# A change to a kernel

A Trainium2 kernel in raw Bass. Each change is traced through the code before it is run; then its result is given, and at the end why.

## The inputs

From the reference program:

~~~python
D_MODEL = 1024
BATCH = 1
SEQ = 512
DEPTH = 2
CHUNK = 64
N_META = 16
HEAD_DIM = 64
N_Q_HEADS = D_MODEL // HEAD_DIM
N_KV_HEADS = N_Q_HEADS // 4
GROUP = N_Q_HEADS // N_KV_HEADS
WINDOW = 128
WINDOW_CHUNKS = WINDOW // CHUNK
CONV_CH = D_MODEL
CONV_K = 31
D_FF = ((8 * D_MODEL // 3 + 127) // 128) * 128
Q_W = N_Q_HEADS * HEAD_DIM
KV_W = N_KV_HEADS * HEAD_DIM
P_IN = 2 * CONV_CH + Q_W + 2 * KV_W + 2 * D_MODEL
EPS = 1e-6
NEG = -1e30
kernel_name = "hybrid_conformer_swa_sink_meta"
_drawn_inputs = setup_inputs
def setup_inputs(seed: int = 0) -> dict:
    key = jax.random.key(seed)
    ks = jax.random.split(key, 24)
    nrm = lambda k, shape, s: jax.random.normal(k, shape, jnp.float32) * s
    gain = lambda k, shape: 1.0 + nrm(k, shape, 0.05)
    return {
        "x": nrm(ks[0], (BATCH, SEQ, D_MODEL), 1.0),
        "meta_tokens": nrm(ks[1], (N_META, D_MODEL), 1.0),
        "ffn1_norm": gain(ks[2], (DEPTH, D_MODEL)),
        "ffn1_w_in": nrm(ks[3], (DEPTH, D_MODEL, 2 * D_FF), D_MODEL ** -0.5),
        "ffn1_w_out": nrm(ks[4], (DEPTH, D_FF, D_MODEL), D_FF ** -0.5),
        "mix_norm": gain(ks[5], (DEPTH, D_MODEL)),
        "w_in": nrm(ks[6], (DEPTH, D_MODEL, P_IN), D_MODEL ** -0.5),
        "gate_bias": nrm(ks[7], (DEPTH, 2 * D_MODEL), 0.02),
        "conv_w": nrm(ks[8], (DEPTH, CONV_K, CONV_CH), CONV_K ** -0.5),
        "conv_b": nrm(ks[9], (DEPTH, CONV_CH), 0.02),
        "conv_ln_g": gain(ks[10], (DEPTH, CONV_CH)),
        "conv_ln_b": nrm(ks[11], (DEPTH, CONV_CH), 0.02),
        "conv_w_out": nrm(ks[12], (DEPTH, CONV_CH, D_MODEL), CONV_CH ** -0.5),
        "q_norm": gain(ks[13], (DEPTH, HEAD_DIM)),
        "k_norm": gain(ks[14], (DEPTH, HEAD_DIM)),
        "attn_sinks": nrm(ks[15], (DEPTH, N_Q_HEADS), 0.5),
        "attn_w_out": nrm(ks[16], (DEPTH, Q_W, D_MODEL), Q_W ** -0.5),
        "w_out": nrm(ks[17], (DEPTH, D_MODEL, D_MODEL), D_MODEL ** -0.5),
        "ffn2_norm": gain(ks[18], (DEPTH, D_MODEL)),
        "ffn2_w_in": nrm(ks[19], (DEPTH, D_MODEL, 2 * D_FF), D_MODEL ** -0.5),
        "ffn2_w_out": nrm(ks[20], (DEPTH, D_FF, D_MODEL), D_FF ** -0.5),
    }
def setup_inputs(seed=0):
    import zlib
    import numpy as np
    out = dict(_drawn_inputs(seed))
    spreads = {}
    factors = {'gate_bias': 8.0,
     'conv_b': 3.191,
     'conv_ln_b': 6.589,
     'q_norm': 8.0,
     'k_norm': 8.0,
     'attn_sinks': 8.0}
    for name, (base, spread) in spreads.items():
        noise = np.random.default_rng([zlib.crc32(name.encode()), seed]).standard_normal(out[name].shape)
        drawn = base * np.exp(spread * noise) if base else spread * noise
        out[name] = __import__('jax').numpy.asarray(drawn.astype(out[name].dtype))
    for name, factor in factors.items():
        out[name] = (out[name] * factor).astype(out[name].dtype)
    return out
~~~

## The kernel

This version passes the check below. Parts that the changes do not touch are left out, as marked.

~~~python
from contextlib import ExitStack
import concourse.bass as bass
from concourse import mybir
F32, F32R = mybir.dt.float32, mybir.dt.float32r
ACT = mybir.ActivationFunctionType
ALU = mybir.AluOpType
AX = mybir.AxisListType
P = 128
DEPTH, D, SEQ, META = 2, 1024, 512, 16
CHUNK, HD, CONV_K = 64, 64, 31
FF = 2816
NT = META + SEQ
# ... lines 13 to 21 left out
NQ, NKV = D // HD, D // HD // 4
GROUPS = NKV
NCH = SEQ // CHUNK
PAD = CHUNK - META
WIN = 2 * CHUNK
NEG = -1e30
EPS = 1e-6
O_B, O_Q = D, 2 * D
O_K = O_Q + NQ * HD
O_V = O_K + NKV * HD
O_GA = O_V + NKV * HD
# ... lines 33 to 64 left out
NPOS = 1 + NCH
SB = 3
NBAT = NPOS // SB
WK = WIN + META
NS = 2 * SB * WK
PW = max(NS, 3 * NT // 2)
MB = 2 * META
MR = SB * MB
STRIP = 32
NSTRIP = P // STRIP
QW = 2 * P
Q_META = QW + 2 * HD
# ... lines 77 to 92 left out
def tok0(pos):
    return 0 if pos == 0 else META + CHUNK * (pos - 1)
def npos(pos):
    return META if pos == 0 else CHUNK
# ... lines 97 to 174 left out
def block_source(n):
# ... lines 176 to 181 left out
    if i == 2:
        return "w_in", ((O_K + HD * g, HD), (O_V + HD * g, HD))
    kind, j = FILL[g][i - 3]
    return "w_in", (({A: 0, B: O_B, GA: O_GA, GB: O_GB}[kind] + j * P, P),)
def build(nc, x, params, qk_gain, sinks, pairs, outs6, outs5, mixes, out):
    rows = lambda w: w.rearrange("l (k p) n -> p l k n", p=P)
    ctx = ExitStack()
    with ctx:
        def sb(name, shape, dt=F32, at=ctx):
            return at.enter_context(nc.sbuf_tensor(name, shape, dt))
        def sem(name):
            return ctx.enter_context(nc.semaphore(name))
# ... lines 194 to 208 left out
        ident, ones = sb("ident", [P, P]), sb("ones", [P, P])
# ... lines 210 to 212 left out
        qk = sb("qk", [HD, 4])
        gkq = sb("gkq", [HD, DEPTH])
        lgkq = sb("lgkq", [HD, 1])
# ... lines 216 to 234 left out
        kvp = sb("kvp", [P, PAD + NT], at=mix)
        kw = sb("kw", [P, META + NCH * WK], at=mix)
        qb = sb("qb", [P, NT, 2], at=mix)
        vw = sb("vw", [P, NCH, HD], at=mix)
        vz = sb("vz", [MR, SB, 2, HD], at=mix)
# ... lines 240 to 252 left out
        po = ctx.enter_context(nc.psum_tensor("po", [P, 4, 512], F32))
        pstat = ctx.enter_context(nc.psum_tensor("pstat", [P, 2, 512], F32))
        ptr = ctx.enter_context(nc.psum_tensor("ptr", [P, 512], F32))
        pov = ctx.enter_context(nc.psum_tensor("pov", [P, 512], F32))
        def score(i, h):
            return pstat[:, h, i * WK:(i + 1) * WK]
        scr = pstat[:, :, 0:SB * WK].rearrange("p h (i k) -> p h i k", k=WK)
        def s_win(i, h):
            a = i * WK + h * META
            return pstat[:, h, a:a + WIN]
        def s_meta(i, h):
            a = i * WK + (1 - h) * WIN
            return pstat[:, h, a:a + META]
        def drops(l, which):
            return l == LAST and which == 2
        def first(post):
            return META if post else 0
# ... lines 270 to 273 left out
        def cols(ap, post=False):
            if post:
                return ap[:, META:].rearrange("p (h n) -> p h n", h=1)
            return two(ap)
        def pieces(post):
            return [(0, META, SEQ)] if post else [(h, h * NH, NH) for h in range(2)]
# ... lines 280 to 288 left out
        def x_bank(j):
            _, c, i = chunk_of(j)
            n = CHUNKS[c][1] - CHUNKS[c][0]
            return (ptr, po[:, 2, :], po[:, 3, :])[(n - 1 - i) % 3][:, 0:of_pair(j)[1]]
# ... lines 293 to 359 left out
        krms_moved, kn_own = sem("krms_moved"), sem("kn_own")
        kn_dup = sem("kn_dup")
        tanh_done, u_ready = sem("tanh_done"), sem("u_ready")
        s_ready, mask_done, m_ready = sem("s_ready"), sem("mask_done"), sem("m_ready")
# ... lines 364 to 390 left out
        def _(sp):
# ... lines 392 to 434 left out
            for l in range(DEPTH):
                stage(2 * l)
                for g in range(GROUPS):
                    sp.wait_ge(kn_ready, l * GROUPS + g + 1)
                    sp.dma_start(kw[HD:P, :], kw[0:HD, :]).then_inc(kn_dup, 16)
# ... lines 440 to 448 left out
            for m in range(KD):
                sp.wait_ge(res_done, (STAGES * len(CHUNKS) - 1) * KD + m + 1)
                sp.dma_start(out[:, m, :], resid[:, m, META:]).then_inc(fin_out, 16)
            sp.wait_ge(fin_out, 16 * KD)
        @block.gpsimd
        def _(pool):
            nc.gpsimd.memset(eps64[:, :], HD * EPS).then_inc(const_done, 1)
            nc.gpsimd.memset(ident[:, :], 0.0).then_inc(const_done, 1)
# ... lines 457 to 459 left out
            nc.gpsimd.affine_select(out=ident[:, :], in_=ident[:, :], compare_op=ALU.not_equal, fill=1.0,
# ... lines 461 to 506 left out
        def _(act):
# ... lines 508 to 511 left out
            def neg(l, n):
# ... lines 513 to 515 left out
                if n in WHOLE:
                    act.wait_ge(cw_in[s], turn * 16)
                    func(mix_units(hi_units, n), mix_units(f32_units, n), ACT.Copy).then_inc(cw_hi, 1)
                    return
                act.wait_ge(w_hi[s], turn * 16)
                func(mix_units(lo_units, n), mix_units(hi_units, n).bitcast(F32), ACT.Copy, scale=-1.0)\
                    .then_inc(w_neg, 1)
            def base_hi(j, between=None):
# ... lines 524 to 527 left out
                func(hi, raw[:, j % 2, KP:3 * KP, :], ACT.Copy).then_inc(a_hi, 1)
# ... lines 529 to 533 left out
                func(units(lo_units, U_A[REGION[j]], 2), hi.bitcast(F32), ACT.Copy, scale=-1.0).then_inc(a_neg, 1)
            def base22_hi(j):
# ... lines 536 to 539 left out
                func(hi, raw[:, j % 2, 0:KP, :], ACT.Copy).then_inc(a22_hi, 1)
# ... lines 541 to 543 left out
                func(units(lo_units, U_A22[REGION[j]], 1), hi.bitcast(F32), ACT.Copy, scale=-1.0)\
                    .then_inc(a22_neg, 1)
            def sum_hi(j, part):
                act.wait_ge(s_sum, 4 * j + 2 * part + 2)
                u = (U_S12, U_S43)[part][REGION[j]]
                func(units(hi_units, u, 2), units(f32_units, u, 2), ACT.Copy).then_inc(s_hi, 1)
            def out_hi(s, c, m):
# ... lines 551 to 554 left out
                func(units(hi_units, u, 2)[:, 0:k, :], units(f32_units, u, 2)[:, 0:k, :], ACT.Copy).then_inc(ob_hi, 1)
            def copy_e1(j):
# ... lines 557 to 560 left out
                func(scratch(j)[4], x_bank(j), ACT.Copy).then_inc(e1_done, 1)
            def copy_e5(j):
                act.wait_ge(blk_used, USED["P5", j])
                act.wait_ge(c22_taken, j)
                func(scratch(j)[3], z_bank(j), ACT.Copy).then_inc(e5_done, 1)
            def copy_e6(j):
                act.wait_ge(blk_used, USED["P6", j])
                act.wait_ge(c11_taken, j + 1)
                func(scratch(j)[4], x_bank(j), ACT.Copy).then_inc(e6_done, 1)
# ... lines 570 to 573 left out
            def inner_hi(j):
                act.wait_ge(h_done, j + 1)
                a, w = of_pair(j)
                func(hh[:, chunk_of(j)[2], a:a + 2 * w], scratch(j)[2], ACT.Copy, scale=-1.0).then_inc(h_hi, 1)
            def x7_parts(l, which, s, m, gain):
                n = norm(l, which)
                a, w = of_pair(s * KF)
                kp, odd = divmod(m, 2)
# ... lines 582 to 587 left out
                func(tmp[:, 3 * w:5 * w] if odd else tmp[:, 6 * w:8 * w], resid[:, m, a:], ACT.Identity,
                     scale=gain).then_inc(b_done, 1)
                if odd:
# ... lines 591 to 594 left out
                    func(x7h[:, kp, 0:n * w], tmp[:, 3 * w:(3 + n) * w], ACT.Copy).then_inc(x7_hi, n // 2)
# ... lines 596 to 598 left out
                if odd:
                    act.wait_ge(t_step, 4 * k + 4)
                    func(x7h[:, kp, 4 * w:7 * w], tmp[:, 0:3 * w], ACT.Copy).then_inc(x7_hi, 1)
                elif s:
                    act.wait_ge(t_step, 4 * k + 1)
                    func(x7h[:, kp, 2 * w:4 * w], tmp[:, 5 * w:7 * w], ACT.Copy).then_inc(x7_hi, 1)
# ... lines 605 to 609 left out
            def gain_of(row, m):
                if row is None:
                    return gnext[:, bass.ds(m, 1)]
                return lp[:, bass.ds(m, 1), row:row + 1].rearrange("p a b -> p (a b)")
# ... lines 614 to 695 left out
                    for m in range(KD):
                        if m:
                            out_hi(s, c, 2 * m + 2)
                        out_hi(s, c, 2 * m + 3)
                        if m == KD - 1 and more:
                            base_hi(j1 + 1)
                        if c == last_chunk:
                            if f == 0 and m == 0:
                                act.wait_ge(lay, l + 1)
                            if f == 0 and m in (5, 7):
                                neg(l, B_MIX + (m - 5) // 2)
                            act.wait_ge(res_done, (s * len(CHUNKS) + c) * KD + m + 1)
                            outer(l, m, 1 if f == 0 else 3, R_MIX if f == 0 else None)
            act.wait_ge(const_done, CONSTS)
            func(negm[:, 0, 0:1], eps1[:, :], ACT.Copy).then_inc(pt_ready, 1)
            act.wait_ge(prm_in, 16)
            for m in range(KD):
                act.wait_ge(x_in[m], 16)
                x7_parts(0, 0, 0, m, prm[:, m, R_FFN1 * DEPTH:R_FFN1 * DEPTH + 1])
                if m == 1:
                    base_hi(0)
                if m == 3:
                    base22_hi(0)
                if m == 5:
                    sum_hi(0, 0)
            sum_hi(0, 1)
            base_hi(1)
            def attn_exp(l, g, b, i):
                if b == 0 and i < lead(l):
                    return
                if i == (lead(l) if b == 0 else 0):
                    act.wait_ge(m_ready, (l * GROUPS + g) * NBAT + b + 1)
                for h in range(2):
                    scale, bias = qrms[:, b * SB + i, h:h + 1], negm[:, i, h:h + 1]
                    at = (2 * i + h) * WK
                    func(pw[:, (b + 1) % 2, at:at + WK], score(i, h),
                         ACT.Exp, scale=scale, bias=bias, accum_out=psum[:, i, h:h + 1])
                if i == SB - 1:
                    func(sexp[:, :, :], sdif[:, :, :], ACT.Exp).then_inc(exp_done, 1)
            def take_windows(l, g, b):
                act.wait_ge(tr_ready, 2 * batch(l, g, b) + 1)
                act.wait_ge(pv_done, batch(l, g, b) + 1)
                func(pt[:, 1:, :, :], ptr[:, :].rearrange("p (i h n) -> p i h n", i=2, h=2), ACT.Copy)\
                    .then_inc(pt_ready, 1)
            def take_metas(l, g, b):
                act.wait_ge(tr_ready, 2 * batch(l, g, b) + 2)
                if b:
                    func(pt[:, 0, :, :], ptr[:, 0:2 * P].rearrange("p (h n) -> p h n", h=2), ACT.Copy)
                func(ptm[:, :], ptr[0:MR, 2 * P:3 * P] if b else pov[0:MR, META_AT:], ACT.Copy).then_inc(pt_ready, 1)
            def o_view(ap3, l, b):
                lo_, hi_ = o_from(l, b), tok0(b * SB + SB - 1) + CHUNK
                return ap3[:, :, lo_:hi_], pov[:, 0:384].rearrange("p (j n) -> p j n", j=2)[:, :, 0:hi_ - lo_]
            def take_o(l, g, b):
                act.wait_ge(pv_done, batch(l, g, b) + 2)
                dst, src = o_view(ah[:, 2 * g:2 * g + 2, :], l, b)
                func(dst, src, ACT.Copy).then_inc(o_hi, 1)
            def head_std(l, g):
                act.wait_ge(qk_stat, l * GROUPS + g + 1)
                func(t0[0:HD, 0:NH], pstat[0:HD, 0, 0:NH], ACT.Sqrt, bias=eps1[0:HD, :], scale=1.0 / HD)
                func(t0[HD:P, 0:NH], pstat[HD:P, 1, 0:NH], ACT.Sqrt, bias=eps1[HD:P, :], scale=1.0 / HD)\
                    .then_inc(kstd_ready, 1)
# ... lines 757 to 763 stand in the diff
                               ACT.Copy)
                ins.then_inc(v_ready, 1)
            def key_factors(l, g):
                act.wait_ge(krms_ready, l * GROUPS + g + 1)
                func(t0[0:HD, NH:], t0[HD:P, 0:NH], ACT.Copy).then_inc(krms_moved, 1)
# ... lines 769 to 775 stand in the diff
            def meta_values(l, g):
                v = kvp[HD:P, PAD:PAD + META]
                v = bass.AP(tensor=v.tensor, offset=v.offset, ap=[v.ap[0], [0, 2], [0, SB], [1, META]])
                to = vm[HD:P, :, :]
                to = bass.AP(tensor=to.tensor, offset=to.offset, ap=[to.ap[0], [MR + META, 2], [MB, SB], [1, META]])
                func(to, v, ACT.Copy)
            def fill_tanh(l, g, i):
                kind, j = FILL[g][i - 3]
                if kind == A:
                    return
                act.wait_ge(out_taken, tile(l, T_MIX) + g * GB_N + i + 3)
                if kind == B:
                    func(t1[:, :], t1[:, :], ACT.Tanh, scale=0.5).then_inc(tanh_done, 1)
                else:
                    buf, row = (ga, R_GA) if kind == GA else (gb, R_GB)
                    a = first(l == LAST)
                    func(buf[:, j, a:], buf[:, j, a:], ACT.Tanh, scale=0.5,
                         bias=lp[:, j, row:row + 1])
            def square_q(l, g, j):
                act.wait_ge(out_taken, tile(l, T_MIX) + g * GB_N + j + 3)
                a = first(l == LAST)
                func(qsq[:, a:, j], qb[:, a:, j], ACT.Square).then_inc(qsq_ready, 1)
            for l in range(DEPTH):
                ffn(l, 0)
                for g in range(GROUPS):
                    def h(i):
                        neg(l, B_MIX + g * GB_N + i + 3)
                    spill = g > 0
                    if spill:
                        take_windows(l, g - 1, 2)
                    if g == 0:
                        neg(l, B_MIX + 2)
                        std(l, 1)
                    h(0)
                    if spill:
                        take_metas(l, g - 1, 2)
                    square_q(l, g, 0)
                    if spill:
                        take_o(l, g - 1, 2)
                    h(1)
                    square_q(l, g, 1)
                    h(2)
                    act.wait_ge(out_taken, tile(l, T_MIX) + g * GB_N + 2 + 3)
                    meta_values(l, g)
                    func(t0[0:HD, 0:NH], kvp[0:HD, PAD:PAD + NH], ACT.Square)
                    func(t0[HD:P, 0:NH], kvp[0:HD, PAD + NH:], ACT.Square).then_inc(ksq_ready, 1)
                    h(3)
                    head_std(l, g)
                    key_factors(l, g)
                    key_windows(l, g)
                    fill_tanh(l, g, 3)
                    h(4)
                    fill_tanh(l, g, 4)
                    h(5)
                    fill_tanh(l, g, 5)
                    for i in range(SB):
                        attn_exp(l, g, 0, i)
                    h(6)
                    fill_tanh(l, g, 6)
                    h(7)
                    take_windows(l, g, 0)
                    take_metas(l, g, 0)
# ... lines 838 to 874 left out
                for k in range(KD):
# ... lines 876 to 879 left out
                    func(xh[:, k, a:], cv[:, k, a:], ACT.Copy).then_inc(ln_hi, 1)
# ... lines 881 to 883 left out
                for m in range(KD):
                    block_hi(B_CONV + 2 + m)
                    act.wait_ge(mg_sum, l * KD + m + 1)
                    func(mh[:, m, a:], t1[:, a:], ACT.Copy).then_inc(mg_hi, 1)
# ... lines 888 to 904 left out
        def _(pe):
            mm, tr = nc.tensor.matmul, nc.tensor.transpose
            def products(l, n, out_slot, kt, mh_, ml_, begin=True, last=True, before=None, mid=None,
# ... lines 908 to 914 left out
                for k in range(k0, kt):
# ... lines 916 to 919 left out
                    for p, (w, v) in enumerate(((wh, mh_), (wh, ml_), (wl, mh_))):
                        for h, t, width in pieces(post):
                            ins = mm(po[:, 2 * out_slot + h, 0:width], w[:, k, :],
# ... lines 923 to 925 left out
                if done:
                    ins.then_inc(blk_used, 1)
            def seventh(name, j, bank, begin=True, ks=range(KP), before=None):
# ... lines 929 to 932 left out
                for kp in ks:
                    if before:
                        before(kp)
                    for p, (a, b) in enumerate(((hi, x7h), (hi, x7l), (lo, x7h))):
                        ins = mm(bank, a[:, kp, :], b[:, kp, cols7], start=begin and kp == 0 and p == 0,
                                 stop=kp == KP - 1 and p == 2, skip_group_check=True)
                if KP - 1 in ks:
                    ins.then_inc(blk_used, 1)
            def free(l, t):
                pe.wait_ge(out_taken, tile(l, t) + 1)
            def stat(l, which):
                acc = acc_m
                pe.wait_ge(acc_done, norm(l, which) * (KD + 2))
                for h, t, width in pieces(drops(l, which)):
                    ins = mm(pstat[:, h, 0:width], ones[:, :], acc[:, t:t + width], start=True, stop=True)
                ins.then_inc(stat_ready, 1)
            def first_stat(m):
                pe.wait_ge(x_sq, m + 1)
                for h, t, width in pieces(False):
                    ins = mm(pstat[:, h, 0:width], ones[:, :], first_sq(m)[:, t:t + width], start=m == 0,
                             stop=m == KD - 1, skip_group_check=True)
                ins.then_inc(sq_used, 1)
# ... lines 955 to 965 left out
            def out_products(s, c, b, ks):
# ... lines 967 to 971 left out
                for k in ks:
# ... lines 973 to 975 left out
                    for p, (w, v) in enumerate(((hi, hh), (hi, hl), (lo, hh))):
                        for h, x, width in pieces(post):
                            ins = mm(po[:, 2 * ps(m) + h, 0:width], w[:, k, :], v[:, t, x:x + width],
                                     start=t == 0 and p == 0, stop=t == CHUNK_T - 1 and p == 2,
                                     skip_group_check=True)
                if size - 1 in ks:
                    ins.then_inc(blk_used, 1)
# ... lines 983 to 1014 left out
                                seventh("P1", j, X, ks=late, before=x7(1))
                            pe.wait_ge(s_lo, 2 * j + 1)
                            bank_free(7)
                            if j:
                                pe.wait_ge(c12_taken, j)
                            if s:
                                seventh("P5", j, Z)
                            else:
                                seventh("P5", j, Z, ks=early)
                                seventh("P1", j, X, ks=late, before=tile_pair)
                                seventh("P5", j, Z, ks=late)
                            seventh("P2", j, Y, ks=late, before=x7(2))
                            if s:
                                stat(l, which)
                        else:
                            seventh("P1", j, X)
                            pe.wait_ge(c11_taken, j)
                            seventh("P2", j, Y)
                            if j == j0:
                                bank_free(7)
                                pe.wait_ge(c12_taken, j)
                            else:
                                late_products(j - 1)
                            pe.wait_ge(s_lo, 2 * j + 1)
                            seventh("P5", j, Z)
                        pe.wait_ge(e1_done, j + 1)
                        seventh("P6", j, X, begin=False, before=x7(3) if opening else None)
                        if j > j0:
                            last_product(j - 1)
                        pe.wait_ge(s_lo, 2 * j + 2)
                        pe.wait_ge(e5_done, j + 1)
                        seventh("P3", j, Z, begin=False)
                    before_b = (s * len(CHUNKS) + c) * NB
                    pe.wait_ge(ob_lo, before_b + 1)
                    pe.wait_ge(c21_taken, j1 - 1)
                    pe.wait_ge(h_lo, j1 - 2)
                    out_products(s, c, 0, range(1))
                    late_products(j1 - 1)
                    out_products(s, c, 0, range(1, 2))
                    last_product(j1 - 1)
                    for b in range(NB):
                        pe.wait_ge(ob_lo, before_b + b + 1)
                        m = b // 2
                        if m > 1 and b % 2 == 0:
                            pe.wait_ge(ffn_taken, before_c + m - 1)
                        out_products(s, c, b, range(0 if b else 2, out_block(s, c, b)[2]))
            pe.wait_ge(const_done, CONSTS)
            pe.wait_ge(halves_done, 2)
            tr(ptr[:, 0:P], ident[:, :], ident[:, :]).then_inc(blk_used, 2)
            mm(ptr[:, 0:1], ident[:, :], ones[:, 0:1], start=True, stop=True).then_inc(pv_done, 1)
            def head_stats(l, g):
                pe.wait_ge(qsq_ready, 2 * (l * GROUPS + g) + 2)
                pe.wait_ge(o_lo, (l * GROUPS + g) * NBAT + 1)
                for r in range(NSTRIP):
                    t = tok0(2 * r + 1)
                    ins = mm(pov[r * STRIP:(r + 1) * STRIP, 0:QW], halves[:, :],
                             qsq[:, t:t + 2 * CHUNK, :].rearrange("p n j -> p (n j)"), start=True, stop=True)
                if not lead(l):
                    ins = mm(pov[0:STRIP, Q_META:], halves[:, :],
                             qsq[:, 0:CHUNK, :].rearrange("p n j -> p (n j)"), start=True, stop=True)
                ins.then_inc(q_stat, 1)
                pe.wait_ge(ksq_ready, l * GROUPS + g + 1)
# ... lines 1077 to 1084 stand in the diff
            def turn_queries(l, g):
                pe.wait_ge(qstd_ready, l * GROUPS + g + 1)
                pe.wait_ge(v_ready, l * GROUPS + g + 1)
                if not lead(l):
                    tr(pov[:, Q_META:Q_META + STRIP], qt[0:STRIP, QW:], ident[0:STRIP, 0:STRIP])
                for c in range(2):
                    ins = tr(pov[:, c * P:(c + 1) * P], qt[:, c * P:(c + 1) * P], ident[:, :])
                ins.then_inc(q_turned, 1)
            def scores(l, g, b):
                n = (l * GROUPS + g) * NBAT + b
                if b == 0:
                    pe.wait_ge(kn_dup, 16 * (l * GROUPS + g + 1))
                else:
                    pe.wait_ge(exp_done, n)
                for i in range(lead(l) if b == 0 else 0, SB):
                    pos = b * SB + i
                    q = qb[:, tok0(pos):tok0(pos) + CHUNK, :].rearrange("p n j -> p (n j)")
                    rows_of = [slice(h * HD, (h + 1) * HD) for h in range(2)]
                    for h, r in enumerate(rows_of):
                        if pos:
                            c = (pos - 1) * WK + (1 - h) * META
                            ins = mm(score(i, h), q[r, :], kw[r, c:c + WK], start=True, stop=True)
                        else:
                            ins = mm(s_meta(i, h), q[r, :], kw[r, 0:META], start=True, stop=True)
                ins.then_inc(s_ready, 1)
            def turn_windows(l, g, b, positions):
                for n, i in enumerate(positions):
                    for h in range(2):
                        at = (2 * i + h) * WK + h * META
                        ins = tr(ptr[:, (2 * n + h) * P:(2 * n + h + 1) * P], pw[:, (b + 1) % 2, at:at + WIN],
                                 ident[:, :])
                return ins
            def turn_later(l, g, b):
                pe.wait_ge(p_ready, batch(l, g, b) + 1)
                pe.wait_ge(pt_ready, 2 * batch(l, g, b) + 1)
                turn_windows(l, g, b, (1, 2)).then_inc(tr_ready, 1)
                if b == 0:
                    tr(pov[0:MR, META_AT:], pm[:, :], ident[:, :]).then_inc(tr_ready, 1)
            def turn_first(l, g, b):
                pe.wait_ge(pt_ready, 2 * batch(l, g, b) + 2)
                turn_windows(l, g, b, (0,))
                tr(ptr[0:MR, 2 * P:3 * P], pm[:, :], ident[:, :]).then_inc(tr_ready, 1)
            def mix_values(l, g, b):
                pe.wait_ge(pt_ready, 2 * batch(l, g, b) + 3)
                pe.wait_ge(o_lo, batch(l, g, b) + 1)
                i0 = metas_from(l, b)
                for i in range(i0, SB):
                    pos = b * SB + i
                    w, off = npos(pos), tok0(pos) - o_from(l, b)
                    dst = pov[:, 0:384].rearrange("p (j n) -> p j n", j=2)[:, :, off:off + w]
                    cut = lambda a: a.rearrange("p (n j) -> p j n", j=2)[:, :, 0:w]
                    if pos:
                        for h in range(2):
                            mm(dst[h * HD:(h + 1) * HD], vw[:, pos - 1, :], cut(pt[:, i, h, :]), start=True,
                               stop=False, skip_group_check=True)
                    for h in range(2):
                        ins = mm(dst[h * HD:(h + 1) * HD], vz[:, i, h, :], cut(ptm[:, :]), start=pos == 0,
                                 stop=True, skip_group_check=True)
                ins.then_inc(pv_done, 1)
            def mixer_in(l):
                for g in range(GROUPS):
# ... lines 1146 to 1180 left out
            for l in range(DEPTH):
# ... lines 1182 to 1185 left out
                def ln_sum(count, done):
                    pe.wait_ge(ln_acc, l * LN_SUMS + count)
                    for h, t, width in pieces(post):
                        ins = mm(pstat[:, h, 0:width], ones[:, :], acc_m[:, t:t + width],
                                 start=True, stop=True)
                    ins.then_inc(done, 1)
# ... lines 1192 to 1206 left out
        def _(dve):
            tt, ts, stt = nc.vector.tensor_tensor, nc.vector.tensor_scalar, nc.vector.scalar_tensor_tensor
            flat = lambda ap: ap.rearrange("p k n -> p (k n)")
            def at(ap, m, t=0):
                return flat(ap[:, bass.ds(m, 1), t:])
            nc.vector.memset(halves[:, :], 0.0).then_inc(halves_zero, 1)
            dve.wait_ge(halves_zero, 1)
            for h in range(2):
                nc.vector.memset(halves[h * HD:(h + 1) * HD, h:h + 1], 1.0).then_inc(halves_done, 1)
            nc.vector.memset(sdif[:, :, :], 0.0).then_inc(out_taken, 2)
            nc.vector.memset(smax[:, :, :], 0.0).then_inc(o_lo, 1)
            def x_lo_part(l, which, m, s, gain):
                n = norm(l, which)
                dve.wait_ge(x_hi, l * KD + m + 1)
                stt(xl[:, m, :], resid[:, m, :], gain, xh[:, m, :].bitcast(F32), ALU.mult, ALU.subtract)\
# ... lines 1222 to 1227 left out
            def x7_operands(l, which, s, m):
                n = norm(l, which)
                a, w = of_pair(s * KF)
                kp, odd = divmod(m, 2)
# ... lines 1232 to 1240 left out
                if not odd:
# ... lines 1242 to 1248 left out
                stt(t2, t1, -1.0, b22, ALU.mult, ALU.subtract).then_inc(t_step, 1)
                dve.wait_ge(t_step, 4 * k + 3)
                stt(t4, t2, -1.0, b21, ALU.mult, ALU.subtract).then_inc(t_step, 1)
# ... lines 1252 to 1306 left out
            def layer_params(l):
                dve.wait_ge(x_sq, norm(l, 0) * KD + KD)
                dve.wait_ge(x7_lo, (2 * l + 1) * KP * X7_PARTS)
                if l == 0:
                    dve.wait_ge(prm_in, 16)
                    dve.wait_ge(par_in, 32)
                    tt(gkq[:, :], qk[:, 0:DEPTH], qk[:, DEPTH:], ALU.mult).then_inc(gkq_done, 1)
                dve.wait_ge(gkq_done, 1)
                single = prm[:, :, 0:TB_GATE].rearrange("p k (r l) -> p k r l", l=DEPTH)
                nc.vector.tensor_copy(lp[:, :, 0:R_GA],
                                      single[:, :, :, bass.ds(l, 1)].rearrange("p k r o -> p k (r o)"))
                nc.vector.tensor_copy(lp[:, :, R_GA:R_CW], prm[:, :, bass.ds(l * 2 + TB_GATE, 2)])
                nc.vector.tensor_copy(lp[:, :, R_CW:], prm[:, :, bass.ds(l * CONV_K + TB_CONV, CONV_K)])
                if l < LAST:
                    nc.vector.tensor_copy(gnext[:, :], prm[:, :, bass.ds(l + R_FFN1 * DEPTH + 1, 1)].rearrange(
                        "p k o -> p (k o)"))
                nc.vector.tensor_copy(lgkq[:, :], gkq[:, bass.ds(l, 1)])
                nc.vector.tensor_copy(lsink[:, :, :], sink[:, bass.ds(l, 1), :, :].rearrange(
                    "p l g h -> p (l g) h")).then_inc(lay0, 1)
                dve.wait_ge(lay0, l + 1)
                ts(lsink[:, :, :], lsink[:, :, :], -1.0, None, ALU.mult)
                ts(lp[:, :, R_GA:R_GB + 1], lp[:, :, R_GA:R_GB + 1], 0.5, None, ALU.mult).then_inc(lay, 1)
# ... lines 1329 to 1357 left out
            def gate_norm(j, h):
# ... lines 1359 to 1363 left out
                tt(g, g, rms[:, a + h * w:a + (h + 1) * w], ALU.mult).then_inc(gate_done, 1)
# ... lines 1365 to 1371 left out
            def inner(j):
# ... lines 1373 to 1376 left out
                tt(h[:, 0:w], x_bank(j), silu[:, 0:w], ALU.mult).then_inc(c21_taken, 1)
                dve.wait_ge(c22_taken, j + 1)
                tt(h[:, w:], h[:, w:], silu[:, w:], ALU.mult).then_inc(h_done, 1)
            def inner_lo(j):
# ... lines 1381 to 1383 left out
                stt(hl[:, i, a:a + 2 * w], scratch(j)[2], -1.0, hh[:, i, a:a + 2 * w].bitcast(F32), ALU.mult,
                    ALU.subtract).then_inc(h_lo, 1)
            def ffn(l, f):
                s = 2 * l + f
                post = s == STAGES - 1
                for c, (ta, tb) in enumerate(CHUNKS):
# ... lines 1390 to 1444 left out
                    for m in range(KD):
# ... lines 1446 to 1454 left out
                        count = (s * len(CHUNKS) + c) * KD + m + 1
                        dve.wait_ge(blk_used, USED["out", s, c, 2 * m + 1])
                        if count > 1:
                            dve.wait_ge(res_done, count - 1)
                        stt(cols(t0[:, :], post), slot(ps(m), post), 0.5, cols(rms[:, :], post), ALU.mult, ALU.mult)\
                            .then_inc(ffn_taken, 1)
                        dve.wait_ge(ffn_taken, count)
                        a = first(post)
                        tt(resid[:, m, a:], resid[:, m, a:], t0[:, a:], ALU.add).then_inc(res_done, 1)
                        if last and f == 0:
                            x_lo_part(l, 1, m, m % 2, lp[:, m, R_MIX:R_MIX + 1])
                        elif last and lw < DEPTH:
                            x7_operands(lw, 0, s + 1, m)
            def mixer_out(l):
                j0 = (2 * l + 1) * KF
                post = l == LAST
                nc.vector.memset(acc_m, 0.0).then_inc(acc_done, 2)
                for m in range(KD):
                    ready(l, B_MO + m)
                    stt(cols(resid[:, m, :], post), slot(ps(m), post), 0.5, cols(resid[:, m, :], post), ALU.mult,
                        ALU.add).then_inc(out_taken, 1)
                    x7_operands(l, 2, 2 * l + 1, m)
                    if m == 0:
                        sum12(j0)
                        sum43(j0)
                    if m in (2, 4):
                        sum_lo(j0, m // 2 - 1)
            def taps(l, begin, last):
                a = first(l == LAST)
                for j, k in ORDER[begin:last]:
                    u = ub[:, j % U_SLOTS, k + a:k + NT]
                    w = lp[:, j, R_CW + k:R_CW + k + 1]
                    if k == 0:
                        dve.wait_ge(u_ready, l * KD + j + 1)
                        ts(cv[:, j, a:], u, w, lp[:, j, R_CB:R_CB + 1], ALU.mult, ALU.add).then_inc(conv_step, 1)
                    else:
                        dve.wait_ge(conv_step, l * KD * CONV_K + STEP_OF[j, k - 1])
                        stt(cv[:, j, a:], u, w, cv[:, j, a:], ALU.mult, ALU.add).then_inc(conv_step, 1)
            def take(l, g, i):
                n = g * GB_N + i
                ready(l, B_MIX + n)
                if i < 2:
                    dst = qb[:, :, i]
                elif i == 2:
                    dst = kvp[:, PAD:]
                else:
                    kind, j = FILL[g][i - 3]
                    if kind == A:
                        if j >= U_SLOTS:
                            dve.wait_ge(conv_step, l * KD * CONV_K + STEP_OF[j - U_SLOTS, CONV_K - 1])
                        stt(two(ub[:, j % U_SLOTS, CONV_K - 1:]), slot(ps(n)), 0.5, two(rms[:, :]),
                            ALU.mult, ALU.mult).then_inc(out_taken, 1)
                        return
                    dst = t1[:, :] if kind == B else (ga if kind == GA else gb)[:, j, :]
                post = short(l, g, i)
                tt(cols(dst, post), slot(ps(n), post), cols(rms[:, :], post), ALU.mult).then_inc(out_taken, 1)
            def glu(l, g, i):
                if i < 3 or FILL[g][i - 3][0] != B:
                    return 0
                j = FILL[g][i - 3][1]
                dve.wait_ge(tanh_done, l * KD + j + 1)
# ... lines 1516 to 1522 stand in the diff
                nc.vector.reciprocal(t0[:, 0:NH], t0[:, 0:NH]).then_inc(krms_ready, 1)
            def own_keys(l, g):
                n = l * GROUPS + g
# ... lines 1526 to 1534 stand in the diff
                if not lead(l):
                    nc.vector.reciprocal(qrms[:, 0, :], pov[:, Q_META:Q_META + 2])
                nc.vector.reciprocal(qrms[:, 1:, :].rearrange("p (r c) h -> p r c h", c=2),
                                     pov[:, 0:QW].rearrange("p (c r x) -> p r c x", c=2, x=STRIP)[:, :, :, 0:2])\
                    .then_inc(qrms_ready, 1)
                dve.wait_ge(qrms_ready, n + 1)
                ts(nqrms[:, :, :], qrms[:, :, :], -1.0, None, ALU.mult)
            MAX_STEPS, DEN_STEPS = 2, 2
            def row_max(l, g, b):
                n = (l * GROUPS + g) * NBAT + b
                dve.wait_ge(s_ready, n + 1)
                if b == 0:
# ... lines 1547 to 1553 stand in the diff
                dve.wait_ge(max_step, n * MAX_STEPS + 1)
                tt(negm[:, :, :], smax[:, :, :], nqrms[:, b * SB:(b + 1) * SB, :], ALU.mult)\
                    .then_inc(max_step, 1)
                dve.wait_ge(max_step, n * MAX_STEPS + 2)
                ns = lsink[:, g:g + 1, :].to_broadcast([P, SB, 2])
                tt(negm[:, :, :], negm[:, :, :], ns, ALU.min).then_inc(neg_step, 1)
                dve.wait_ge(neg_step, n + 1)
                tt(sdif[:, :, :], negm[:, :, :], ns, ALU.subtract).then_inc(m_ready, 1)
            def norm_p(l, g, b):
                n = (l * GROUPS + g) * NBAT + b
                dve.wait_ge(exp_done, n + 1)
                tt(rden[:, :, :], psum[:, :, :], sexp[:, :, :], ALU.add).then_inc(den_step, 1)
                dve.wait_ge(den_step, DEN_STEPS * n + 1)
                nc.vector.reciprocal(rden[:, :, :], rden[:, :, :]).then_inc(den_step, 1)
                dve.wait_ge(den_step, DEN_STEPS * n + 2)
                i0 = metas_from(l, b)
                w = pw[:, (b + 1) % 2, 0:NS].rearrange("p (i k) -> p i k", k=2 * WK)
                rd = rden[:, :, :].rearrange("p i (h o) -> p i h o", o=1)[:, i0:, :, :]
                dve.wait_ge(tr_ready, 2 * batch(l, g, b))
                tt(pm[:, :].rearrange("p (i h k) -> p i h k", i=SB, h=2)[:, i0:, :, :],
                   w[:, i0:, WIN:WIN + MB].rearrange("p i (h k) -> p i h k", h=2),
                   rd.to_broadcast([P, SB - i0, 2, META]), ALU.mult)
                i1 = 0 if b else 1
                win = bass.AP(tensor=w.tensor, offset=w[:, i1:, :].offset,
                              ap=[w.ap[0], [2 * WK, SB - i1], [WK + META, 2], [1, WIN]])
                rd = rden[:, :, :].rearrange("p i (h o) -> p i h o", o=1)[:, i1:, :, :]
                tt(win, win, rd.to_broadcast([P, SB - i1, 2, WIN]), ALU.mult).then_inc(p_ready, 1)
            def o_lo_part(l, g, b):
                dve.wait_ge(o_hi, (l * GROUPS + g) * NBAT + b + 1)
                a, z = o_from(l, b), tok0(b * SB + SB - 1) + CHUNK
                src = pov[:, 0:384].rearrange("p (j n) -> p j n", j=2)[:, :, 0:z - a]
                js = slice(2 * g, 2 * g + 2)
                tt(al[:, js, a:z], src, ah[:, js, a:z].bitcast(F32), ALU.subtract).then_inc(o_lo, 1)
            for l in range(DEPTH):
# ... lines 1588 to 1594 stand in the diff
                rms_of(l, 1)
                dve.wait_ge(rms_ready, rms_turns(2 * l + 1))
                tap, inputs = 0, 0
                for g in range(GROUPS):
                    for i in range(GB_N):
                        if i == 9:
                            o_lo_part(l, g, 0)
                        if i == 5:
                            query_rms(l, g)
                        take(l, g, i)
                        if i == 1 and g:
                            o_lo_part(l, g - 1, 2)
                        if i == 3:
                            head_rms(l, g)
                        if i == 5:
                            row_max(l, g, 0)
                        if i == 6:
                            norm_p(l, g, 0)
                        if i == 8:
                            norm_p(l, g, 1)
                            row_max(l, g, 2)
                        if i == 10:
                            o_lo_part(l, g, 1)
                        n = tap
                        while n < min(tap + TAPS[i], len(ORDER)) and ORDER[n][0] < inputs:
                            n += 1
                        if i == 3:
                            between = min(tap + 1, n)
                            taps(l, tap, between)
                            own_keys(l, g)
                            tap = between
                        taps(l, tap, n)
                        tap = n
                        inputs += glu(l, g, i)
                        if i == 6:
                            row_max(l, g, 1)
                        if i == 9:
                            norm_p(l, g, 2)
                post = l == LAST
                a = first(post)
                def whole_lo(m):
                    if m >= KD:
                        return
                    n = B_CONV + m
                    dve.wait_ge(cw_hi, l * KD + m + 1)
                    tt(mix_units(lo_units, n), mix_units(f32_units, n), mix_units(hi_units, n).bitcast(F32),
                       ALU.subtract).then_inc(cw_lo, 1)
                def take_att(m):
                    ready(l, B_ATT + m)
                    stt(cols(gb[:, m, :], post), cols(gb[:, m, :], post), 1.0, slot(ps(m), post), ALU.add, ALU.mult)\
                        .then_inc(out_taken, 1)
                late = len(ORDER) - tap
                taps(l, tap, tap + min(late, LATE))
                if late > LATE:
                    o_lo_part(l, GROUPS - 1, 2)
                    taps(l, tap + LATE, len(ORDER))
                dve.wait_ge(conv_step, (l + 1) * KD * CONV_K)
                n = l * LN_SUMS
                for k in range(1, KD):
                    if k > 1:
                        dve.wait_ge(ln_acc, n + k - 1)
# ... lines 1656 to 1662 left out
                for k in range(KD + 1):
                    if k < KD:
                        stt(cols(cv[:, k, :], post), bank(pstat, post), -1.0 / D, cols(cv[:, k, :], post), ALU.mult,
# ... lines 1666 to 1680 left out
                for k in range(KD + 1):
                    if k < KD:
                        tt(cv[:, k, a:], cv[:, k, a:], rms[:, a:], ALU.mult).then_inc(ln_y, 1)
# ... lines 1684 to 1695 left out
                for m in range(KD):
# ... lines 1697 to 1699 left out
                    stt(cols(t1[:, :], post), cols(ga[:, m, :], post), 1.0, slot(ps(m), post), ALU.add, ALU.mult)\
# ... lines 1701 to 1708 left out
def laid_out(inputs):
# ... lines 1710 to 1730 left out
    return {
# ... lines 1732 to 1734 left out
        "sinks": np.ascontiguousarray(np.tile(heads, (HD, 1, 1, 1))),
# ... lines 1736 to 1753 left out
~~~

## The check

Each version is built for the chip and then run in the instruction-level simulator with its race detector on. The run must end, and the outputs must be finite and agree with the reference within bounds. A version can fail by a data race, a semaphore race, a deadlock, NaN or inf, wrong values, a read of memory that it has not written, or a refusal by the build. The simulator fills memory that was never written with NaN and refuses most reads of bytes that still belong to an earlier tile.

## Change 1, to the kernel above

~~~diff
--- before.py
+++ after.py
@@ -757,7 +757,10 @@
                 if not lead(l):
                     func(qt[0:STRIP, QW:], pov[0:STRIP, Q_META:], ACT.Sqrt, bias=eps64[0:STRIP, :])
                 func(qt[:, 0:QW], pov[:, 0:QW], ACT.Sqrt, bias=eps64[:, :]).then_inc(qstd_ready, 1)
-                func(vw[:, :, :], ptr[:, :].rearrange("p (c d) -> p c d", d=HD), ACT.Copy)
+                turned = ptr[:, 0:NCH // 2 * HD].rearrange("p (c d) -> p c d", d=HD)
+                func(vw[:, 1::2, :], turned, ACT.Copy)
+                func(vw[0:HD, 0::2, :], turned[0:HD], ACT.Copy)
+                func(vw[HD:P, 2::2, :], turned[HD:P, 0:NCH // 2 - 1, :], ACT.Copy)
                 for i in range(SB):
                     a = i * MB
                     ins = func(vz[a:a + MB, i, :, :], pov[a:a + MB, QW:QW + 2 * HD].rearrange("p (h d) -> p h d", h=2),
@@ -769,7 +772,8 @@
             def key_windows(l, g):
                 act.wait_ge(kn_own, l * GROUPS + g + 1)
                 own = kw[0:HD, META:].rearrange("p (c n) -> p c n", n=WK)
-                func(own[:, 1:, 0:CHUNK], own[:, 0:NCH - 1, CHUNK:WIN], ACT.Copy)
+                func(own[:, 1::2, 0:CHUNK], own[:, 0::2, 0:CHUNK], ACT.Copy)
+                func(own[:, 2::2, CHUNK:WIN], own[:, 1:NCH - 1:2, CHUNK:WIN], ACT.Copy)
                 m = kw[0:HD, 0:META]
                 m = bass.AP(tensor=m.tensor, offset=m.offset, ap=[m.ap[0], [0, NCH], [1, META]])
                 func(own[:, :, WIN:], m, ACT.Copy).then_inc(kn_ready, 1)
@@ -1077,8 +1081,9 @@
                 for h in range(2):
                     mm(pstat[:, h, 0:NH], ones[h * HD:(h + 1) * HD, :], t0[h * HD:(h + 1) * HD, 0:NH],
                        start=True, stop=True)
-                for c in range(NCH):
-                    tr(ptr[:, c * HD:(c + 1) * HD], kvp[HD:P, c * CHUNK:c * CHUNK + WIN], ident[HD:P, HD:P])
+                for c in range(NCH // 2):
+                    t = PAD + META + c * WIN
+                    tr(ptr[:, c * HD:(c + 1) * HD], kvp[HD:P, t:t + WIN], ident[HD:P, HD:P])
                 for h in range(2):
                     ins = tr(pov[0:MR, QW + h * HD:QW + (h + 1) * HD], vm[HD:P, h, :], ident[HD:P, HD:P])
                 ins.then_inc(qk_stat, 1)
@@ -1516,7 +1521,10 @@
                 u = ub[:, j % U_SLOTS, CONV_K - 1:]
                 stt(u, t1[:, :], 1.0, u, ALU.add, ALU.mult).then_inc(u_ready, 1)
                 return 1
-            windows = kw[0:HD, META:].rearrange("p (c n) -> p c n", n=WK)
+            def own_places(n):
+                w = kw[0:HD, META:]
+                return bass.AP(tensor=w.tensor, offset=w.offset,
+                               ap=[w.ap[0], [2 * WK, n], [WK + CHUNK, 2], [1, CHUNK]])
             def head_rms(l, g):
                 n = l * GROUPS + g
                 dve.wait_ge(kstd_ready, n + 1)
@@ -1526,9 +1534,8 @@
                 dve.wait_ge(krms_moved, n + 1)
                 k, r = kvp[0:HD, PAD:], t0[0:HD, :]
                 stt(kw[0:HD, 0:META], k[:, 0:META], lgkq[:, :], r[:, 0:META], ALU.mult, ALU.mult)
-                chunks = lambda a: a[:, META:].rearrange("p (c n) -> p c n", n=CHUNK)
-                stt(windows[:, :, CHUNK:WIN], chunks(k), lgkq[:, :], chunks(r), ALU.mult, ALU.mult)\
-                    .then_inc(kn_own, 1)
+                chunks = lambda a: a[:, META:].rearrange("p (c s n) -> p c s n", s=2, n=CHUNK)
+                stt(own_places(NCH // 2), chunks(k), lgkq[:, :], chunks(r), ALU.mult, ALU.mult).then_inc(kn_own, 1)
             def query_rms(l, g):
                 n = l * GROUPS + g
                 dve.wait_ge(q_turned, n + 1)
@@ -1547,7 +1554,7 @@
                     for h in range(2):
                         if not lead(l):
                             nc.vector.memset(s_win(0, h), NEG)
-                        nc.vector.memset(s_win(1, h)[:, 0:CHUNK], NEG).then_inc(mask_done, 1)
+                        nc.vector.memset(s_win(1, h)[:, CHUNK:WIN], NEG).then_inc(mask_done, 1)
                     dve.wait_ge(mask_done, 2 * (l * GROUPS + g + 1))
                 nc.vector.tensor_reduce(smax[:, :, :].rearrange("p i h -> p h i"), scr, AX.X,
                                         ALU.max).then_inc(max_step, 1)
@@ -1588,7 +1595,8 @@
                 ffn(l, 0)
                 nc.vector.memset(ub[:, :, 0:CONV_K - 1], 0.0)
                 nc.vector.memset(kvp[:, 0:PAD], 0.0)
-                nc.vector.memset(kw[0:HD, META:META + CHUNK], 0.0)
+                nc.vector.memset(kw[0:HD, META + CHUNK:META + WIN], 0.0)
+                nc.vector.memset(vw[HD:P, 0:1, :], 0.0)
                 nc.vector.memset(vz[:, :, :, :], 0.0)
                 nc.vector.memset(vm[:, :, :], 0.0)
                 nc.vector.memset(pm[:, :], 0.0)
~~~

### Trace

1. The diff, hunk by hunk.
 - ACT, after `qk_stat`: one copy of 512 columns of `ptr` into `vw` becomes three copies from `ptr` columns 0:256. The `vz` loop and `v_ready` stay.
 - ACT `key_windows`: one shift copy in `kw` becomes two strided copies. `kn_ready` stays on the meta copy.
 - PE: eight transposes into `ptr` become four, reading `kvp` from `PAD + META + c * WIN`.
 - DVE: `windows` goes and `own_places` comes, a hand-built access pattern on `kw`.
 - DVE `own_keys`: same operation, new destination order; `kn_own` kept.
 - DVE `row_max`: the memset of `s_win(1, h)` moves to `CHUNK:WIN`.
 - DVE per layer: the `kw` zero moves to `META + CHUNK:META + WIN`, and `vw[HD:P, 0:1, :]` is zeroed.

2. Constants: META 16, CHUNK 64, WIN 128, WK 144, NCH 8, PAD 48, NT 528. `kvp` has 576 columns and `kw` has 16 + 8*144 = 1168.

3. Own keys. `own_places(4)` starts at column 16, with steps 288 (4), 208 (2) and 1 (64).
 - k=0, s=0 gives columns 16..79: window 0, offset 0. s=1 gives 224; window 1 starts at 160, so that is offset 64.
 - k=3, s=1 starts at 16+864+208 = 1088; window 7 starts at 1024, again offset 64, ending at 1151 of 1168.
 - The source `chunks(k)` splits 512 columns as 4 x 2 x 64, so (k, s) is chunk 2k+s.
 - Even chunks therefore sit in the low half of their own window and odd chunks in the high half. All later dims stay inside the partition's row, as the Trainium skill's SBUF page demands of dims after dim 0.

4. Are three free dims legal on this output? The destination has partition plus three dims; `chunks(k)` and `chunks(r)` are contiguous. `norm_p` gives `tt` the hand-built `win` of the same rank for output and input, and the skill describes operands by a 4-D tensor layout. Both inputs start at partition 0, so they share a quadrant. No refusal follows.

5. Previous keys in `key_windows`.
 - `own[:, 1::2, 0:CHUNK]` is windows 1,3,5,7, from windows 0,2,4,6 low halves: chunks 0,2,4,6. Window 1 is then [chunk 0, chunk 1].
 - `own[:, 2::2, CHUNK:WIN]` is windows 2,4,6, from `own[:, 1:NCH - 1:2, CHUNK:WIN]`, windows 1,3,5: chunks 1,3,5. Window 4 is [chunk 4, chunk 3].
 - Counts agree, 4 and 4, then 3 and 3.
 - Does the second copy read what the first wrote? The first writes odd low halves, and the second reads odd high halves, which DVE wrote before `kn_own`. No dependency lies between the two ACT instructions.

6. Who writes the remaining piece of `kw`, window 0 high half, columns 80..143? The new memset covers exactly `16+64:16+128`. Neither ACT copy nor `own_places` touches it, so it lasts over the layer's four groups, and it is rewritten after each `ffn(l, 0)`. The DMA `kw[HD:P, :]` from `kw[0:HD, :]` reads only written bytes. The old zero at 16..79 is no longer needed, since chunk 0 goes there.

7. Are writes to `kw` still behind the last readers? The old DVE write and the old ACT write together covered the same window bytes. DVE still waits for `krms_moved`, ACT for `kn_own`. In group g the path is `qk_stat`, `kstd_ready`, `krms_ready`, `krms_moved`. The printed tail of the previous group's use is PE `scores` after `kn_dup`; the PE group order itself is left out. The change removes no wait. Each half of a window keeps one writing engine over all groups, so no new cross-engine write pair arises.

8. The mask. For pos 1, `scores` reads `kw` from column 16 for h=0 and from 0 for h=1; `s_win` adds `h * META`. Window 0 thus lands at the start of `s_win(1, h)` in both cases. Its previous half is 64:128, which the new memset fills with NEG. `mask_done` still gets one increment per h, two per group, and the wait is `2 * (l * GROUPS + g + 1)`. Same banks, same `s_ready` wait in front.

9. Values. The transposes read t = 64 + 128c: c=0 reads 64..191, c=3 reads 448..575, the end of `kvp`. Column 64 is token 16, the first after the meta tokens. Output `ptr[:, 64c:64c+64]` puts chunk 2c on partitions 0..63 and chunk 2c+1 on 64..127.
 - `vw[:, 1::2, :]`: window 2c+1 gets [2c, 2c+1], as in step 5.
 - `vw[0:HD, 0::2, :]`: window 2c low gets chunk 2c.
 - `vw[HD:P, 2::2, :]` from `turned[HD:P, 0:3]`: window 2 high gets chunk 1, window 6 high chunk 5.
 - Input and output partitions match in every copy, starting at 0 or 64.
 - Key order and value order agree for every window. `mix_values` contracts over the partition with `vw[:, pos - 1, :]`, and softmax sums do not care about the permutation. No causal or position term depends on place within the window in the printed code.

10. Does anything read `vw[HD:P, 0]` unwritten? pos 1 multiplies it by masked probabilities. Zero times NaN would be NaN, so the memset matters. It is program-ordered on DVE before `take`, whose `out_taken` leads ACT on to the copies, and before `norm_p`, whose `p_ready` leads PE to `turn_later`, then `pt_ready`, then `mix_values`. ACT never writes those bytes, so they stay zero through all groups of a layer.

11. Can the memset hit a buffer still in use? `vw` is made in the `mix` stack, and what shares its bytes is in lines left out.
 - At the end of `ffn`, DVE has waited for `USED["out", s, c, 2 * m + 1]` at m=7, the last out products, so PE's reads and the ACT copies feeding them are over.
 - The destination of ACT's last `outer` calls is unprinted, and `x_lo_part` consumes the `xh` that follows.
 - The neighbours in that stack, `kvp`, `kw` and `vz`, take memsets at this same point.
 - In layer 1, PE's earlier reads of `vw` lie behind `mixer_out` and an entire FFN.
 - No printed line gives a conflict.

12. PSUM `ptr`. Columns 256:512 are no longer written for values and no longer read for them. The next writer of `ptr` is `turn_windows`, after `turn_queries` has waited for `v_ready`. That increment sits on the last `vz` copy, after all three `vw` copies; ScalarE is strict FIFO in the Trainium skill. Reads begin after `qk_stat`, attached to a later transpose, and PSUM writes land in issue order on TensorE. No bank is opened to two engines.

13. `windows` has no other printed use. The `kvp` pad memset is now merely idle, and the shapes of the strided slices were counted above. Semaphore totals are unchanged everywhere.

14. Weighing: no fault met. The riskiest new access is PE's read of `vw[HD:P, 0, :]` for pos 1, closed by `nc.vector.memset(vw[HD:P, 0:1, :], 0.0)` after each `ffn(l, 0)`; what remains is the unseen sharing of `vw`'s bytes. The forecast is that the version passes, with the same results up to rounding.

Verdict before the run: it passes the check (chance of passing: 90 in 100).

### Result

The version was refused by the build.

~~~text
AssertionError: scalar_tensor_tensor: out lowers to [[1168, 64], [288, 4], [208, 2], [1, 64]], which has 3 free dimensions of more than one element; the compiler back end takes at most two besides the partition dimension (contiguous dimensions merge: slice or rearrange the operand so that they do, or issue one scalar_tensor_tensor per outer index) (the compiler back end: "ScalarTensorTensor instruction requires 2D or 3D inputs")
  line 1759, in kernel: build(nc, *args, out)
  line 1211, in build: @block.vector
  line 1632, in _: own_keys(l, g)
  line 1538, in own_keys: stt(own_places(NCH // 2), chunks(k), lgkq[:, :], chunks(r), ALU.mult, ALU.mult).then_inc(kn_own, 1)
~~~

## Trying a fix

The build refuses the output of `stt(own_places(NCH // 2), ...)` in `own_keys`. Change 1 brought in that operand: 288 is `2 * WK`, 208 is `WK + CHUNK`, and the counts are 4, 2 and 64. A run of 64 columns does not reach the next step of 208, and twice 208 is 416, not 288, so no two dims merge. Three free dims remain where `scalar_tensor_tensor` takes two; 1168 and 64 in front are the row and the partitions. The `tt` in `norm_p` is a different instruction, so its three free dims prove nothing here. A repair has to write the same chunks with two free dims: one operation for the even windows' low halves, one for the odd windows' high halves, and one `kn_own` increment after both. The other changed copies and memsets have at most two free dims.

~~~diff
--- before.py
+++ after.py
@@ -1522,8 +1522,5 @@
                 stt(u, t1[:, :], 1.0, u, ALU.add, ALU.mult).then_inc(u_ready, 1)
                 return 1
-            def own_places(n):
-                w = kw[0:HD, META:]
-                return bass.AP(tensor=w.tensor, offset=w.offset,
-                               ap=[w.ap[0], [2 * WK, n], [WK + CHUNK, 2], [1, CHUNK]])
+            windows = kw[0:HD, META:].rearrange("p (c n) -> p c n", n=WK)
             def head_rms(l, g):
                 n = l * GROUPS + g
@@ -1536,5 +1533,8 @@
                 stt(kw[0:HD, 0:META], k[:, 0:META], lgkq[:, :], r[:, 0:META], ALU.mult, ALU.mult)
                 chunks = lambda a: a[:, META:].rearrange("p (c s n) -> p c s n", s=2, n=CHUNK)
-                stt(own_places(NCH // 2), chunks(k), lgkq[:, :], chunks(r), ALU.mult, ALU.mult).then_inc(kn_own, 1)
+                for s in range(2):
+                    ins = stt(windows[:, s::2, s * CHUNK:(s + 1) * CHUNK], chunks(k)[:, :, s, :], lgkq[:, :],
+                              chunks(r)[:, :, s, :], ALU.mult, ALU.mult)
+                ins.then_inc(kn_own, 1)
             def query_rms(l, g):
                 n = l * GROUPS + g
~~~

Each output now has free dims [288, 4] and [1, 64], and each tensor input [128, 4] and [1, 64], so the refused shape is gone. The two operations write disjoint halves, and `kn_own` still rises once per group, on the later DVE operation, as it already covered the meta keys' write before. The data order is that of the change. What remains is a fault that the build stopped too early to show, chiefly the new `vw` memset against whatever shares its bytes. Chance of passing: 88 in 100.

The patched version passed the check.

The run confirms that the split cures the fault: each half is its own `stt` with two free dims, and the whole check passes, though the patched version was not run on a chip. The key and value order of the change is kept. What is given up is the single operation for all eight chunks. The `vw` memset, the forecast's main worry, raised no fault. No other printed place needs mending.

## Why change 1 failed

The deciding rule comes from the message: after contiguous dimensions merge, an operand of `scalar_tensor_tensor` may keep at most two free dimensions of more than one element. The inputs are not the obstacle, since all dimensions of `chunks(k)` merge into one run of 512. Before the change `windows[:, :, CHUNK:WIN]` lowered to [144, 8], [1, 64], and those two free dimensions protected the line.

On a chip. The build refuses this version, so no program exists and nothing reaches a chip.

The trace in hindsight. Step 4 went wrong. It asked the right question, "Are three free dims legal on this output?", and closed it with `norm_p`, which "gives `tt` the hand-built `win` of the same rank". But the printed aliases make `tt` `nc.vector.tensor_tensor` and `stt` `nc.vector.scalar_tensor_tensor`. That a rank accepted by one holds for the other was assumed. The 4-D tensor layout on the SBUF page of the Trainium skill is a general encoding, not the limit of a particular instruction; the skill's page on DVE scalar operands names a layout with three 3-D patterns, so layouts differ in rank.

The printed `stt` operands gave a warning: none of those in the passing kernel needs three free dimensions after merging. Step 3 already had the steps of the new pattern, enough to see that nothing merges. Step 14 then ranked PE's read of the zeroed `vw` bytes as the riskiest new access and left the new output out.

Step 7 is inexact on one point that did no harm: for window 0 the old pair of writes covered the high half, while the new pair covers the low half. Steps 5, 8 and 9, on key order, the mask and value order, hold in the patched version, which keeps that order and rewrites only the write in `own_keys` and the view of its destination.

To carry over. When a change gives a `scalar_tensor_tensor` operand a hand-built or strided pattern, merge its contiguous dimensions and count the free ones of more than one element that are left: more than two is refused. A `tensor_tensor` that takes the same rank proves nothing for it.
